# A change to a kernel

A Trainium2 kernel in raw Bass. Each change is traced through the code before it is run; then its result is given, and at the end why.

## The inputs

From the reference program:

~~~python
D_MODEL = 1024
BATCH = 1
SEQ = 1024
DEPTH = 1
N_MIXERS = 2
EPS = 1e-6
ATT_Q_HEADS = 16
ATT_KV_HEADS = 4
ATT_GROUP = ATT_Q_HEADS // ATT_KV_HEADS
ATT_HEAD_DIM = 64
WINDOW = 128
ATT_BLOCK = 128
REL_BUCKETS = 32
REL_MAX_DIST = 128
RET_HEADS = 4
RET_QK_DIM = D_MODEL // RET_HEADS
RET_V_DIM = 2 * RET_QK_DIM
RET_CHUNK = 128
ROPE_BASE = 10000.0
FFN_HIDDEN = -(-8 * D_MODEL // (3 * 256)) * 256
CHUNK = 64
N_MOD = 6
M_HEADS = 4
M_QK_DIM = 128
M_V_DIM = 256
M_QK_WIDTH = M_HEADS * M_QK_DIM
M_V_WIDTH = M_HEADS * M_V_DIM
CONV_WIDTH = 4
A_HEADS = 8
Q_LORA = 384
KV_LORA = 256
QK_NOPE = 128
QK_ROPE = 64
V_HEAD = 128
A_V_WIDTH = A_HEADS * V_HEAD
ROPE_THETA = 10000.0
Q_BLOCK = 128
N_BRANCHES = 2
IN_SIZES = (M_QK_WIDTH, M_QK_WIDTH, M_V_WIDTH, M_V_WIDTH, M_HEADS, M_HEADS,
            Q_LORA, KV_LORA, QK_ROPE, N_BRANCHES * D_MODEL)
D_IN = sum(IN_SIZES)
IN_SPLIT_POINTS = tuple(sum(IN_SIZES[:i + 1]) for i in range(len(IN_SIZES) - 1))
N_GROUPS = 4
def setup_inputs(seed=0):
    out = dict(first_inputs(seed))
    for name, value in second_inputs(seed + 1).items():
        if name != "x":
            out[name + "_2"] = value
    return out
def setup_inputs(seed=0):
    import zlib
    import numpy as np
    out = dict(_drawn_inputs(seed))
    spreads = {}
    factors = {'att_sink': 64.0,
     'mix_norm_pre': 3.931,
     'mix_norm_post': 2.864,
     'ffn_norm_pre': 2.675,
     'ffn_norm_post': 3.423,
     'mod_b_2': 3.458,
     'norm1_g_2': 8.0,
     'conv_b_2': 8.0,
     'igate_b_2': 64.0,
     'fgate_b_2': 7.545,
     'q_norm_g_2': 8.0,
     'kv_norm_g_2': 8.0,
     'w_uq_2': 3.751,
     'norm2_g_2': 5.39,
     'b_group_2': 7.762,
     'b_router_2': 8.0,
     'final_norm_g_2': 7.517}
    for name, (base, spread) in spreads.items():
        noise = np.random.default_rng([zlib.crc32(name.encode()), seed]).standard_normal(out[name].shape)
        drawn = base * np.exp(spread * noise) if base else spread * noise
        out[name] = __import__('jax').numpy.asarray(drawn.astype(out[name].dtype))
    for name, factor in factors.items():
        out[name] = (out[name] * factor).astype(out[name].dtype)
    return out
~~~

## The kernel

This version passes the check below. Parts that the changes do not touch are left out, as marked.

~~~python
from contextlib import ExitStack
import numpy as np
import concourse.bass as bass
from concourse import mybir
F32 = mybir.dt.float32
F32R = mybir.dt.float32r
I32 = mybir.dt.int32
U32 = mybir.dt.uint32
ACT = mybir.ActivationFunctionType
ALU = mybir.AluOpType
AX = mybir.AxisListType
P = 128
D = 1024
KD = D // P
S = 1024
NB = S // P
HALF = 512
EPS = 1e-6
FFN = 2816
KF = FFN // P
KIB = 1024
BASE = 16512
X_AT = BASE
A_AT = X_AT + 32 * KIB
B_AT = A_AT + 64 * KIB
W_AT = B_AT + 64 * KIB
C_AT = W_AT + 24 * KIB
FREE_AT = C_AT + 4 * KIB
# ... lines 29 to 33 left out
        self.psum = ctx.enter_context(nc.psum_tensor("psum", [P, 8, HALF], F32))
        at = C_AT
        self.ones = self.place("ones", [P, P], F32, at)
        self.ident = self.place("ident", [P, P], F32, at + 512)
        self.mod = self.place("mod", [P, 96], F32, at + 1024)
        self.gains = self.place("gains", [P, 8, KD], F32, at + 1408)
        self.act_c = self.place("act_c", [P, 2 * KD], F32, at + 1664)
        self.mod_bias = self.place("mod_bias", [P, 96], F32, at + 1792)
        self.eps = self.place("eps", [P, 1], F32, at + 2176)
        self.x = self.place("x_res", [P, KD, S], F32, X_AT)
    def place(self, name, shape, dt, at):
        return self.nc.alloc_sbuf_tensor_at(name, shape, dt, offset=at)
    def sem(self, name):
        s = self.nc.alloc_semaphore(name=name)
        self.sems.append(s)
        return s
# ... lines 50 to 53 left out
    def weights(self, name, kw, raw_at=None):
        at = W_AT if raw_at else W_AT + 8 * kw
        raw = self.place(name + "_w_raw", [P, 2, kw], F32, raw_at or W_AT)
# ... lines 57 to 61 left out
    def __init__(self, chip, name, w_dram, cond_at, mod_at, places, cols=384):
        self.chip, self.w_dram, self.cond_at, self.mod_at, self.COLS = chip, w_dram, cond_at, mod_at, cols
        self.w = (chip.place(name + "_w0", [P, self.SPLIT, self.COLS], F32, places[0]),
                  chip.place(name + "_w1", [P, KD - self.SPLIT, self.COLS], F32, places[1]))
        self.acc = chip.place(name + "_acc", [P, self.COLS], F32, FREE_AT)
        self.w_in, self.summed, self.turned = (chip.sem(f"{name}_{x}") for x in ("w_in", "summed", "turned"))
    def on_sp(self, sp, t):
        sp.wait_ge(self.summed, KD * t + KD)
        cut = self.SPLIT * self.COLS
        for w, part in zip(self.w, (slice(0, cut), slice(cut, KD * self.COLS))):
            sp.dma_start(w[:].rearrange("p k n -> p (k n)"),
                         self.w_dram[ds(t), :, part].rearrange("s p n -> p (s n)")).then_inc(self.w_in, 16)
# ... lines 74 to 98 left out
        at = self.mod_at
# ... lines 100 to 102 left out
    root, done = (chip.sem(f"{name}_{s}") for s in ("root", "done"))
    sums = chip.psum[:, bank:bank + n // HALF, :].rearrange("p h t -> p (h t)")
    def on_dve(dve):
        dve.wait_ge(root, 1)
        nc.vector.reciprocal(out[:], out[:]).then_inc(done, 1)
        dve.wait_ge(done, 1)
    def on_act(act):
        act.wait_ge(summed, 1)
        nc.scalar.activation(out[:], sums, ACT.Sqrt, scale=1.0 / width, bias=chip.eps[:, 0:1]).then_inc(root, 1)
    return on_dve, on_act
def norm_modulate(chip, name, xs, n_k, n, load_x=None, update=None, gain=None, scale_col=None, shift_col=None,
                  hi=None, lo=None, store_x=None, whole=None, beside=None):
# ... lines 115 to 123 left out
    x_in = [chip.sem(f"{name}_x_in{u}") for u in range(4)]
# ... lines 125 to 254 left out
def gemm(chip, name, w_dram, n_m, n_k, hi, lo, n, banks_read, on_act=None, on_dve=None, on_pool=None,
         on_sp=None, on_pe=None, start=None, end=None, chunks=1, raw_at=None, halves=None):
# ... lines 257 to 384 left out
def project(chip, name, w_dram, n_k, hi, lo, n, y, acc, post_gain, gate_col, chunks=1, raw_at=None, load_x=None, beside=None, halves=None):
    nc = chip.nc
    sq = [chip.place(f"{name}_sq{u}", [P, n], F32, FREE_AT + (5 + 4 * u) * KIB) for u in range(2)]
    coef = chip.place(name + "_coef", [P, KD], F32, FREE_AT + 13 * KIB + 256)
    squared, added, copied, coef_made = (chip.sem(f"{name}_{x}") for x in ("squared", "added", "copied", "coef_made"))
    x_in = chip.sem(name + "_x_in")
    def start_sp(sp):
        if load_x is not None:
            sp.dma_start(chip.x[:], load_x).then_inc(x_in, 16)
# ... lines 394 to 407 left out
    def on_act(act, j, u, sums, used, done):
        act.wait_ge(used, done)
        act.wait_ge(added, 2 * j + u + 1)
        nc.scalar.activation(sq[u][:], sums, ACT.Square).then_inc(squared, 1)
        if gate_col is None:
            nc.scalar.copy(tile_of(y, 2 * j + u), sums).then_inc(copied, 1)
        else:
            nc.scalar.activation(tile_of(y, 2 * j + u), sums, ACT.Identity, scale=coef[:, ds(2 * j + u)]).then_inc(copied, 1)
# ... lines 416 to 422 left out
    def on_dve(dve, j, u, sums, used, done):
        if beside:
            beside.on_dve(nc.vector, 2 * j + u)
        dve.wait_ge(squared, 2 * j + u + 3)
        dve.wait_ge(added, 2 * j + u + 2)
        nc.vector.tensor_tensor(acc[:], acc[:], sq[u][:], ALU.add).then_inc(added, 1)
# ... lines 429 to 446 left out
        silu_made, gated_made, hi_made, lo_made = (chip.sem(f"{nm}_{s}") for s in ("silu", "gated_", "g_hi_made", "g_lo_made"))
        def start_act(act):
            act.sem_inc(silu_made, 1)
        def on_act(act, j, u, sums, used, done):
            if u == 0:
                act.wait_ge(used, done)
                act.wait_ge(gated_made, j + 1)
                nc.scalar.activation(silu[:], sums, ACT.Silu).then_inc(silu_made, 1)
# ... lines 455 to 479 left out
def token_major(chip, pe, a_hi, a_lo, w_hi, w_lo, n_k, width, before, summed, bank=0):
# ... lines 481 to 489 left out
class BandWeights:
    KW = KD * P
    def __init__(self, chip, w_dram):
        self.nc, self.w_dram = chip.nc, w_dram
        self.raw = chip.place("ba_raw", [P, 2, self.KW], F32, B_AT + 24 * KIB)
        self.hi = chip.place("ba_w_hi", [P, 3, self.KW], F32R, W_AT)
        self.lo = chip.place("ba_w_lo", [P, 3, self.KW], F32R, W_AT + 12 * KIB)
        self.w_in = [chip.sem(f"ba_w_in{u}") for u in range(2)]
        self.hi_made, self.lo_made = chip.sem("ba_hi_made"), chip.sem("ba_lo_made")
# ... lines 499 to 509 left out
def opening(chip, A, h_hi, h_lo, v, bias, bias_table_dram, weights):
# ... lines 511 to 513 left out
    SH, SC = 0, KD
# ... lines 515 to 530 left out
    turned = chip.place("bias_turned", [P, AH, BAND], F32, B_AT + 32 * KIB)
# ... lines 532 to 535 left out
    x_in, sc_in, sh_in = ([chip.sem(f"op_{n}_in{u}") for u in range(4)] for n in ("x", "sc", "sh"))
# ... lines 537 to 707 left out
            v_.tensor_copy(bias[:], turned[:, :, ::-1]).then_inc(q["bias"], 1)
def band_attention(chip, weights, sink_dram, h_hi, h_lo, bias, v, y):
# ... lines 710 to 726 left out
    MX, NM, RS, RD = range(4)
# ... lines 728 to 737 left out
        def _(sp):
            sp.dma_start(sinks[:], sink_dram.broadcast_to([P, AH])).then_inc(sink_in, 16)
            with sp.Fori(1, AG) as g:
                for m in range(3):
                    weights.load(sp, g, m)
# ... lines 743 to 888 left out
    def __init__(self, chip, name, y, hi, lo, n_k, slot=0):
        self.nc, self.y, self.hi, self.lo, self.n_k, self.slot = chip.nc, y, hi, lo, n_k, slot
        self.hi_made, self.lo_made = chip.sem(name + "_hi_made"), chip.sem(name + "_lo_made")
    def on_act(self, act):
        for k in range(self.n_k):
            self.nc.scalar.copy(self.hi[:, k, :], self.y[:, k, :]).then_inc(self.hi_made, 1)
    def on_dve(self, dve):
        for k in range(self.n_k):
            dve.wait_ge(self.hi_made, k + 1)
            self.nc.vector.tensor_tensor(self.lo[:, k, :], self.y[:, k, :], self.hi[:, k, :].bitcast(F32),
                                         ALU.subtract).then_inc(self.lo_made, 1)
# ... lines 900 to 907 left out
    copied = chip.sem("lat_copied")
    def on_act(act, j, u, sums, used, done):
        act.wait_ge(used, done)
        nc.scalar.copy(tile_of(lat, 2 * j + u), sums).then_inc(copied, 1)
# ... lines 912 to 916 left out
    turned = chip.place("rk_turned", [P, S], F32, W_AT + 12 * KIB)
    loaded, made, folded = chip.sem("rk_loaded"), chip.sem("rk_made"), chip.sem("rk_folded")
    def on_sp(sp):
        sp.dma_start(table[:], rope_dram).then_inc(loaded, 16)
        sp.dma_start(fold[:], fold_dram).then_inc(loaded, 16)
    def on_dve(dve):
        dve.wait_ge(loaded, 32)
        nc.vector.tensor_tensor(turned[:], lat1, table[:], ALU.mult).then_inc(made, 1)
        dve.wait_ge(folded, 1)
        nc.vector.tensor_copy(key[:], chip.psum[:, 4:6, :].rearrange("p h t -> p (h t)"))
# ... lines 927 to 932 left out
def latent_attention(chip, w_dram, cq, ckv, table, key, y):
    nc = chip.nc
    WQ, WR, WK, WV, WN = 0, Q_K * P, 2 * Q_K * P, (2 * Q_K + KV_K) * P, (2 * Q_K + 2 * KV_K) * P
    raw = chip.place("la_raw", [P, WN], F32, W_AT)
# ... lines 937 to 950 left out
    MX, NM, RS, RD = range(4)
# ... lines 952 to 956 left out
    def two(b):
        return chip.psum[:, b:b + 2, :].rearrange("p h t -> p (h t)")
    with nc.Block() as block:
        @block.sync
        def _(sp):
            with sp.Fori(0, MH) as h:
                sp.wait_ge(lo_made, h + 1)
                sp.dma_start(raw[:], w_dram[ds(h), :, :].rearrange("h p n -> p (h n)")).then_inc(w_in, 16)
        @block.gpsimd
        def _(pool):
            pool.sem_inc(lo_made, 1)
            with pool.Fori(0, MH) as h:
                pool.wait_ge(hi_made, h + 1)
                nc.gpsimd.tensor_tensor(w_lo[:], raw[:], w_hi[:].bitcast(F32), ALU.subtract).then_inc(lo_made, 1)
# ... lines 971 to 1097 left out
XH, XV, TAPS = 4, 2, 4
def gate_rows(chip, gates, bias_dram, rows_dram, g_cols):
    nc = chip.nc
    r = chip.place("gr_rows", [XH, 7, S], F32, B_AT)
    bias = chip.place("gr_bias", [XH, 2], F32, FREE_AT)
    ONE, LI, F, T, B, G, M = range(7)
    g_blocks = chip.place("gr_blocks", [XH * NB, P], F32, FREE_AT + KIB)
    loaded, step, stored, g_in, g_turned = (chip.sem("gr_" + s) for s in ("loaded", "step", "stored", "g_in", "g_turned"))
    with nc.Block() as block:
        @block.sync
        def _(sp):
            sp.dma_start(bias[:], bias_dram).then_inc(loaded, 16)
            sp.wait_ge(step, 14)
            for i, row in enumerate((M, T, G)):
                sp.dma_start(rows_dram[i, :, :], r[:, row, :]).then_inc(stored, 16)
            sp.wait_ge(stored, 48)
            sp.dma_start(g_blocks[:], rows_dram[2, :, :].rearrange("h (n p) -> (h n) p", p=P)).then_inc(g_in, 16)
        @block.tensor
        def _(pe):
            pe.wait_ge(g_in, 16)
            nc.tensor.transpose(chip.psum[:, 0, 0:XH * NB], g_blocks[:], chip.ident[0:XH * NB, 0:XH * NB]).then_inc(g_turned, 1)
# ... lines 1119 to 1150 left out
def mlstm(chip, w_dram, wv_dram, conv_dram, rows_dram, g_cols, h_hi, h_lo, y):
    nc = chip.nc
    KW, VW, NT = KD * P, XV * P, 4
# ... lines 1154 to 1156 left out
    raw = chip.place("ml_raw", [P, 2, KW], F32, X_AT + 4 * KIB)
# ... lines 1158 to 1188 left out
    def two(b):
        return chip.psum[:, b:b + 2, :].rearrange("p h t -> p (h t)")
# ... lines 1191 to 1394 left out
def merge(chip, name, w_dram, h, branch, out, part_dram, last, halves):
    nc = chip.nc
    th = chip.place(name + "_th", [P, S], F32, FREE_AT)
    mix = chip.place(name + "_mix", [P, 2, S], F32, FREE_AT + 4 * KIB)
    part = chip.place(name + "_part", [P, S], F32, FREE_AT + 12 * KIB)
    th_made, mixed, part_in, stored, added = (chip.sem(f"{name}_{x}") for x in ("th_made", "mixed", "part_in", "stored", "added"))
# ... lines 1401 to 1412 left out
    def on_dve(dve, j, u, sums, used, done):
# ... lines 1414 to 1431 left out
    def start_sp(sp):
        if not last:
            sp.sem_inc(stored, 16)
# ... lines 1435 to 1440 left out
def gated_output(chip, w_dram, hi, lo, gate_col, load_x, halves):
# ... lines 1442 to 1444 left out
    sq = [chip.place(f"go_sq{u}", [P, S], F32, FREE_AT + (8 + 4 * u) * KIB) for u in range(2)]
    halved, added, squared, summed = (chip.sem("go_" + x) for x in ("halved", "added", "squared", "summed"))
    x_in = [chip.sem(f"go_x_in{u}") for u in range(2)]
    def start_sp(sp):
        for u in range(2):
            sp.sem_inc(x_in[u], 16)
    def on_sp(sp, j, u):
        m = 2 * j + u
        sp.wait_ge(halves.lo_made, m + 1)
        sp.wait_ge(x_in[u], 16 * j + 16)
        sp.dma_start(tile_of(chip.x, m), load_x[:, ds(m), :].rearrange("p m t -> p (m t)")).then_inc(x_in[u], 16)
    def start_act(act):
        act.sem_inc(summed, 1)
    def on_act(act, j, u, sums, used, done):
        act.wait_ge(added, 2 * j + u + 3)
        act.wait_ge(summed, 2 * j + u + 1)
        nc.scalar.activation(sq[u][:], tile_of(chip.x, 2 * j + u), ACT.Square).then_inc(squared, 1)
# ... lines 1462 to 1467 left out
    def on_dve(dve, j, u, sums, used, done):
# ... lines 1469 to 1473 left out
        dve.wait_ge(summed, 2 * j + u + 1)
        nc.vector.tensor_tensor(acc[:], acc[:], sq[1 - u][:], ALU.add).then_inc(summed, 1)
    gemm(chip, "go", w_dram, KD, KD, hi, lo, S, lambda pe, j, u: pe.wait_ge(added, 2 * j + u + 1),
         on_act=on_act, on_dve=on_dve, on_sp=on_sp, start={"act": start_act, "dve": start_dve, "sp": start_sp}, halves=halves)
    return acc, sq[1]
G, EPG, TOPK, DE = 4, 8, 2, 256
NE = G * EPG
N_MORE = (TOPK * S - NE) // P
# ... lines 1482 to 1489 stand in the diff
    rstd = chip.place("n3_rstd", [P, S], F32, W_AT + 12 * KIB)
    wr = chip.place("ro_wr", [P, KD, N_OUT], F32, W_AT)
    br = chip.place("ro_br", [N_OUT, 1], F32, W_AT + 2 * KIB)
    coef = chip.place("n3_coef", [P, KD], F32, W_AT + 2 * KIB + 64)
    at = W_AT + 3 * KIB
    s8 = chip.place("ro_s8", [P, 16, NB], F32, at)
    g4 = chip.place("ro_g4", [P, 3, NB, G], F32, at + KIB)
    e8 = chip.place("ro_e8", [P, 5, NB, EPG], F32, at + 2 * KIB)
# ... lines 1498 to 1504 stand in the diff
    both = chip.place("ro_both", [P, TOPK, NB, NE], F32, FREE_AT + 9 * KIB)
    blk = chip.place("ro_blk", [P, N_MORE, NE], F32, FREE_AT + 11 * KIB)
# ... lines 1507 to 1510 left out
    at = FREE_AT + 16 * KIB
    iota = chip.place("ro_iota", [P, P], F32, at)
    upper = chip.place("ro_upper", [P, P], F32, at + 512)
    tok = chip.place("ro_tok", [P, TOPK, NB], F32, at + KIB)
    row = chip.place("ro_row", [P, 1], F32, at + KIB + 64)
# ... lines 1516 to 1526 stand in the diff
    def two(b):
        return chip.psum[:, b:b + 2, :].rearrange("p h t -> p (h t)")
# ... lines 1529 to 1532 left out
    with nc.Block() as block:
        @block.sync
        def _(sp):
            sp.dma_start(wr[:].rearrange("p k n -> p (k n)"), wr_dram).then_inc(q["small_in"], 16)
            sp.dma_start(br[:], br_dram).then_inc(q["small_in"], 16)
# ... lines 1538 to 1552 stand in the diff
                nc.gpsimd.iota(tok[:, c, :], pattern=[[TOPK * P, NB]], base=c - TOPK * S, channel_multiplier=TOPK,
# ... lines 1554 to 1561 left out
            pool.wait_ge(q["bits"], 7)
# ... lines 1563 to 1569 stand in the diff
                if t >= 2:
                    pe.wait_ge(q["copied"], t - 1)
# ... lines 1572 to 1575 left out
                mm.then_inc(q["turned"], 1)
            for n in range(2):
# ... lines 1578 to 1586 stand in the diff
                    mm = nc.tensor.matmul(chip.psum[0:N_OUT, 2 + n, :], wr[:, k, :], half(h[:, k, :], n),
# ... lines 1588 to 1593 left out
            mm.then_inc(q["logits"], 1)
# ... lines 1595 to 1614 left out
        def _(act):
            def copy(t):
                act.wait_ge(q["turned"], t + 1)
                i = t - NB
                if i >= 2:
                    act.wait_ge(t_stored[i % 2], 16 * (i // 2))
                nc.scalar.copy(x_tm[:, t, :] if t < NB else tm[:, i % 2, :], two(4 + 2 * (t % 2))).then_inc(q["copied"], 1)
            def whole(n):
                for k in range(KD):
                    act.wait_ge(q["t"], KD * n + k + 1)
                    nc.scalar.activation(half(h[:, k, :], n), tt[k % 4][:], ACT.Identity, scale=coef[:, k:k + 1],
                                         bias=chip.mod[:, shift_col + k:shift_col + k + 1]).then_inc(q["whole"], 1)
            nc.scalar.activation(warm[:], chip.ones[:, 0:1], ACT.Sqrt)
            for n in range(2):
                act.wait_ge(q["summed"], n + 1)
                nc.scalar.activation(half(rstd, n), chip.psum[:, n, :], ACT.Sqrt, scale=1.0 / D, bias=chip.eps[:, 0:1])\
# ... lines 1631 to 1636 stand in the diff
                copy(t)
            whole(1)
            act.wait_ge(q["small_in"], 32)
            for n in range(2):
                act.wait_ge(q["product"], n + 1)
                nc.scalar.activation(half(lgt, n), chip.psum[0:N_OUT, 2 + n, :], ACT.Identity, bias=br[:, 0:1]).then_inc(q["lgt"], 1)
# ... lines 1643 to 1645 left out
            nc.scalar.activation(g4[:, 1, :, :], g4[:, 0, :, :], ACT.Exp).then_inc(q["exps"], 1)
            nc.scalar.activation(s8[:, 7, :], s8[:, 6, :], ACT.Exp).then_inc(q["exps"], 1)
        @block.vector
        def _(dve):
            n_links = [0]
            def link(instruction):
                n_links[0] += 1
                instruction.then_inc(q["link"], 1)
# ... lines 1654 to 1659 stand in the diff
                dve.wait_ge(q["rstd"], n + 1)
                for k in range(KD):
                    if KD * n + k >= 4:
                        dve.wait_ge(q["whole"], KD * n + k - 3)
# ... lines 1664 to 1690 left out
            v.tensor_tensor(m, o32[:, 0, :, :], o32[:, 1, :, :], ALU.add).then_inc(q["m_made"], 1)
# ... lines 1692 to 1697 left out
            v.tensor_tensor(o32[:, 3, :, :], csum[:].rearrange("p e t -> p t e"), m, ALU.subtract).then_inc(q["before"], 1)
# ... lines 1699 to 1701 left out
            dve.sem_inc(q["exps"], 1)
# ... lines 1703 to 1722 left out
            link(v.tensor_reduce(slot[:], both[:].rearrange("p c t e -> p (c t) e"), axis=AX.X, op=ALU.add))
            link(v.tensor_copy(slot_i[:, 0, :], slot[:]))
# ... lines 1725 to 1731 stand in the diff
                link(v.tensor_tensor(of_blk[:, js, :], iota[:, 0:N_BLK].rearrange("p (o n) -> p o n", o=1).broadcast_to(wide),
# ... lines 1733 to 1735 left out
                v.tensor_tensor(of_blk[:, js, :], of_blk[:, js, :], col(tok[:, c, :]).broadcast_to(wide),
                                ALU.mult).then_inc(q["hot"], 1)
# ... lines 1738 to 1741 left out
            v.tensor_copy(more_rows[:], blk_e[:, 1, :])
# ... lines 1743 to 1755 stand in the diff
        order.append(more)
        more += 1
        for _ in range(2):
# ... lines 1759 to 1762 left out
class ExpertWeights:
    CH, GC, DC = 1024, 4, 2
    def __init__(self, chip, gu_dram, d_dram):
# ... lines 1766 to 1768 left out
        self.d_raw = [chip.place(f"ex_d_raw{u}", [P, self.DC * self.CH], F32, at)
                      for u, at in enumerate((A_AT + 48 * KIB, B_AT + 48 * KIB, B_AT + 16 * KIB))]
# ... lines 1771 to 1777 stand in the diff
            engine.wait_ge(more, 16 * (e - NE + 1))
        else:
            engine.wait_ge(own[i % 3], 16 * sum(k % 3 == i % 3 and self.order[k] < NE for k in range(i + 1)))
# ... lines 1781 to 1784 left out
    def load_more_g(self, pool, i, rows):
        pool.indirect_dma_start(out=self.g_raw[i % 3][:], out_offset=None, in_=self.gu_dram[:, :],
                                in_offset=bass.IndirectOffsetOnAxis(ap=rows, axis=0),
                                bounds_check=NE * P - 1, oob_is_err=False).then_inc(self.more_g_in, 16)
    def load_more_d(self, pool, i, rows):
# ... lines 1790 to 1796 stand in the diff
    LAST = N_BLK - 1
# ... lines 1798 to 1804 left out
    sil = chip.place("ex_silu", [P, DE], F32, FREE_AT + 8 * KIB)
    a_tm = chip.place("ex_a", [P, DE], F32, FREE_AT + 9 * KIB)
# ... lines 1807 to 1815 stand in the diff
    def flat(t, i):
# ... lines 1817 to 1826 left out
            engine.wait_ge(q["d_lo_made"], DC * (i - 2))
# ... lines 1828 to 1833 stand in the diff
                    raw.load_g(sp, i, order[i])
# ... lines 1835 to 1856 stand in the diff
                if i + 3 <= LAST and order[i + 3] >= NE:
# ... lines 1858 to 1865 left out
                    store(i - 1)
# ... lines 1867 to 1872 stand in the diff
                pe.wait_ge(x_in[i % 3], 16 * (i // 3 + 1))
# ... lines 1874 to 1878 left out
                mm.then_inc(q["x_turned"], 1)
# ... lines 1880 to 1894 left out
            def down(i):
# ... lines 1896 to 1899 left out
                for n in range(DC):
# ... lines 1901 to 1905 left out
                    mm.then_inc(q["d_used"], 1)
            def turn_a(i):
                pe.wait_ge(q["a_made"], i + 1)
                for n in range(DC):
# ... lines 1910 to 1915 stand in the diff
                if i >= 1:
# ... lines 1917 to 1922 left out
        def _(act):
# ... lines 1924 to 1972 left out
                    copy_out(i - 1)
# ... lines 1974 to 1979 stand in the diff
                dve.wait_ge(q["g_hi_made"], GC * i + n + 1)
# ... lines 1981 to 1989 left out
            def split_a(i):
                dve.wait_ge(q["a_hi_made"], i + 1)
                nc.vector.tensor_tensor(a_lo[:, i % 2, :], psum_a(i), a_hi[:, i % 2, :].bitcast(F32),
                                        ALU.subtract).then_inc(q["a_lo_made"], 1)
            def gated(i):
# ... lines 1995 to 2004 stand in the diff
                    split_a(i - 1)
# ... lines 2006 to 2013 left out
                    split_g(i + 1, 3)
# ... lines 2015 to 2107 stand in the diff
        low = 32 * KIB
        bias_rows = nc.dram_tensor("bias_rows", [AH, HALF], F32).ap()
        x_mid = nc.dram_tensor("x_mid", [P, KD, S], F32).ap()
# ... lines 2111 to 2117 stand in the diff
        h = pair("h1", A_AT)
        bias = chip.place("bias", [P, AH, BAND], F32, X_AT)
# ... lines 2120 to 2161 left out
        squares = gated_output(chip, A["w_out"], merged_s[0], merged_s[1], 64, x_mid,
                     halves=Halves(chip, "me_s", merged, merged_s[0], merged_s[1], KD))
# ... lines 2164 to 2180 stand in the diff
        return w.reshape(chunks, n_k, P, n_m, P).transpose(3, 0, 2, 1, 4).reshape(n_m * chunks, P, n_k * P)
# ... lines 2182 to 2224 left out
    gains = [columns(I[k][0]) for k in ("mix_norm_pre", "mix_norm_post", "ffn_norm_pre", "ffn_norm_post",
# ... lines 2226 to 2246 left out
        "w_route": row_tiles(np.concatenate([I["w_group_2"][0], I["w_router_2"][0]], 1)),
# ... lines 2248 to 2265 left out
~~~

## The check

Each version is built for the chip and then run in the instruction-level simulator with its race detector on. The run must end, and the outputs must be finite and agree with the reference within bounds. A version can fail by a data race, a semaphore race, a deadlock, NaN or inf, wrong values, a read of memory that it has not written, or a refusal by the build. The simulator fills memory that was never written with NaN and refuses most reads of bytes that still belong to an earlier tile. The race detector takes semaphore waits and drains, with what follows from them, as order. Queue order serves between TensorE's matmuls and transposes, except in the row-tile case below; on another engine it does not order a compute instruction's write after an earlier compute instruction's read, whatever the distance. It also counts as data races, when nothing orders them, two engines on one PSUM bank and 32-partition quadrant, reads included; two matmuls from different row tiles of one tiling mode into one bank and quadrant; and two Pool instructions in which different Q7 cores both read or both write the same 16 partitions, the cores being counted from each operand's start partition. A wait on an engine's compute instruction covers its earlier compute instructions. Most reads of SBUF or PSUM bytes last written under another tensor's name are refused, padding included.

## Change 1, to the kernel above

~~~diff
--- before.py
+++ after.py
@@ -1482,8 +1482,8 @@
 N_BLK = NE + N_MORE
 N_OUT = G + NE
 FAR = 1000.0
-def norm_route(chip, gain, scale_col, shift_col, wr_dram, br_dram, h, h_tm_dram, x_tm, weights, more_rows, place_ids, token_ids,
-               xg, raw, squares):
+def norm_route(chip, gain, scale_col, shift_col, wr_dram, br_dram, h, h_tm_dram, x_tm, slot_w, more_rows, token_ids,
+               xg, raw, squares, sums_dram, gate_col, gate_r, weights, in_blk, of_blk):
     nc = chip.nc
     x = chip.x
     tt = [chip.place(f"n3_t{u}", [P, HALF], F32, B_AT + (56 + 2 * u) * KIB) for u in range(4)]
@@ -1498,7 +1498,7 @@
     prod = chip.place("ro_prod", [P, NB, G, EPG], F32, at + 4 * KIB)
     lgt = chip.place("ro_logits_t", [N_OUT, S], F32, W_AT + 8 * KIB)
     o32 = chip.place("ro_o32", [P, 6, NB, NE], F32, FREE_AT)
-    c32 = chip.place("ro_c32", [P, 5, NE], F32, FREE_AT + 6 * KIB)
+    c32 = chip.place("ro_c32", [P, 5, NE], F32, FREE_AT + 14 * KIB)
     n32 = chip.place("ro_n32", [P, 2, NE], I32, FREE_AT + 6 * KIB + 640)
     keep = chip.place("ro_keep", [P, NE, NB], F32, FREE_AT + 7 * KIB)
     csum = chip.place("ro_csum", [P, NE, NB], F32, FREE_AT + 8 * KIB)
@@ -1516,11 +1516,13 @@
     own = chip.place("ro_own", [P, NE], F32, at + KIB + 128)
     beyond = chip.place("ro_beyond", [P, NE], F32, at + KIB + 256)
     warm = chip.place("ro_warm", [P, 1], F32, at + KIB + 384)
-    in_blk = chip.place("ro_in_blk", [P, TOPK * NB, P], F32, X_AT)
-    of_blk = chip.place("ro_of_blk", [P, TOPK * NB, N_BLK], F32, X_AT + 8 * KIB)
+    place_ids = chip.place("ro_place", [P, N_BLK], I32, at + KIB + 480)
+    zero = chip.place("ro_zero", [P, D // 4], F32, at + 2 * KIB)
+    diag = xg[2][:].rearrange("p (k t) -> p k t", k=KD)
     tm = chip.place("ro_tm", [P, 2, D], F32, X_AT + 16 * KIB)
     names = ("small_in", "bits", "coef", "summed", "root", "rstd", "t", "whole", "product", "lgt",
-             "logits", "turned", "copied", "exps", "link", "m_made", "before", "ranked", "hot", "placed")
+             "logits", "turned", "copied", "exps", "link", "m_made", "before", "ranked", "hot", "placed",
+             "zero_made", "zeroed", "cleared", "ids", "diag_made", "spread", "gate_made")
     q = {n: chip.sem("ro_" + n) for n in names}
     t_stored = [chip.sem(f"ro_t_stored{u}") for u in range(2)]
     GL, EL = slice(0, G), slice(G, N_OUT)
@@ -1538,15 +1540,19 @@
             for i in range(2):
                 raw.load_g(sp, i, i)
                 raw.load_d(sp, i, i)
+            sp.wait_ge(q["zero_made"], 1)
+            for c in range(4):
+                sp.dma_start(sums_dram[:, c * (D // 4):(c + 1) * (D // 4)].rearrange("(i p) d -> p i d", p=P),
+                             zero[:].rearrange("p (o d) -> p o d", o=1).broadcast_to([P, NB, D // 4])).then_inc(q["zeroed"], 16)
             for i in range(NB):
                 sp.wait_ge(q["copied"], NB + i + 1)
                 sp.dma_start(h_tm_dram[i * P:(i + 1) * P, :], tm[:, i % 2, :]).then_inc(t_stored[i % 2], 16)
             raw.load_g(sp, 2, 2)
             raw.load_d(sp, 2, 2)
-            for u in range(2):
-                sp.wait_ge(t_stored[u], 16 * NB // 2)
+            sp.wait_ge(q["zeroed"], 64)
         @block.gpsimd
         def _(pool):
+            nc.gpsimd.memset(zero[:], 0.0).then_inc(q["zero_made"], 1)
             nc.gpsimd.iota(iota[:], pattern=[[1, P]], base=0, channel_multiplier=0,
                            allow_small_or_imprecise_dtypes=True).then_inc(q["bits"], 1)
             for c in range(TOPK):
@@ -1563,7 +1569,15 @@
             nc.gpsimd.affine_select(out=upper[:], in_=upper[:], compare_op=ALU.is_gt, fill=0.0, base=0,
                                     pattern=[[1, P]], channel_multiplier=-1).then_inc(q["bits"], 1)
             for u in range(3):
-                nc.gpsimd.memset(xg[u][:], 0.0)
+                if u == 2:
+                    pool.wait_ge(q["spread"], 1)
+                nc.gpsimd.memset(xg[u][:], 0.0).then_inc(q["cleared"], 1)
+            pool.wait_ge(q["cleared"], 3)
+            pool.wait_ge(q["ids"], 2)
+            for u in range(2):
+                pool.wait_ge(t_stored[u], 16 * NB // 2)
+            for i in range(3):
+                raw.gather(nc.gpsimd, i, xg, h_tm_dram, token_ids)
         @block.tensor
         def _(pe):
             def turn(t):
@@ -1578,9 +1592,15 @@
                 nc.tensor.matmul(chip.psum[:, n, :], chip.ones[:], half(squares[0], n), start=True, stop=False)
                 nc.tensor.matmul(chip.psum[:, n, :], chip.ones[:], half(squares[1], n), start=False, stop=True)\
                     .then_inc(q["summed"], 1)
+            pe.wait_ge(q["diag_made"], 1)
+            for n in range(2):
+                mm = nc.tensor.matmul(chip.psum[:, 2 + n, :], chip.ones[:], diag[:, 4 * n:4 * n + 4, :].rearrange("p k t -> p (k t)"),
+                                      start=True, stop=True)
+            mm.then_inc(q["spread"], 1)
             for t in range(4):
                 turn(t)
             pe.wait_ge(q["small_in"], 32)
+            pe.wait_ge(q["gate_made"], 1)
             for n in range(2):
                 for k in range(KD):
                     pe.wait_ge(q["whole"], KD * n + k + 1)
@@ -1631,6 +1651,8 @@
                     .then_inc(q["root"], 1)
             for t in range(2):
                 copy(t)
+            act.wait_ge(q["spread"], 1)
+            nc.scalar.copy(gate_r[:], two(2)).then_inc(q["gate_made"], 1)
             act.wait_ge(q["coef"], 1)
             whole(0)
             for t in range(2, 4):
@@ -1654,6 +1676,9 @@
                 dve.wait_ge(q["link"], n_links[0])
             v = nc.vector
             v.scalar_tensor_tensor(coef[:], chip.mod[:, scale_col:scale_col + KD], 1.0, gain, ALU.add, ALU.mult).then_inc(q["coef"], 1)
+            v.tensor_tensor(diag, chip.ident[:].rearrange("p (o t) -> p o t", o=1).broadcast_to([P, KD, P]),
+                            chip.mod[:, gate_col:gate_col + KD].rearrange("p (k o) -> p k o", o=1).broadcast_to([P, KD, P]),
+                            ALU.mult).then_inc(q["diag_made"], 1)
             for n in range(2):
                 dve.wait_ge(q["root"], n + 1)
                 v.reciprocal(half(rstd, n), half(rstd, n)).then_inc(q["rstd"], 1)
@@ -1725,7 +1750,6 @@
             link(v.tensor_scalar(slot_i[:, 1, :], slot_i[:, 0, :], 7, None, ALU.logical_shift_right))
             link(v.tensor_scalar(slot_i[:, 2, :], slot_i[:, 0, :], P - 1, None, ALU.bitwise_and))
             link(v.tensor_copy(slot_f[:], slot_i[:, 1:3, :]))
-            dve.wait_ge(q["turned"], NB)
             for c in range(TOPK):
                 js = slice(c * NB, (c + 1) * NB)
                 wide = [P, NB, N_BLK]
@@ -1743,13 +1767,13 @@
             dve.wait_ge(q["exps"], 3)
             link(v.tensor_reduce(s8[:, 3, :], g4[:, 1, :, :], axis=AX.X, op=ALU.add))
             link(v.scalar_tensor_tensor(s8[:, 4, :], s8[:, 7, :], 1.0, s8[:, 3, :], ALU.add, ALU.mult))
-            link(v.reciprocal(s8[:, 5, :], s8[:, 4, :]))
-            link(v.tensor_copy(weights[:, :, 0], s8[:, 5, :]))
-            v.tensor_tensor(weights[:, :, 1], s8[:, 5, :], s8[:, 7, :], ALU.mult)
+            link(v.reciprocal(weights[:, 0, :], s8[:, 4, :]))
+            link(v.tensor_tensor(weights[:, 1, :], weights[:, 0, :], s8[:, 7, :], ALU.mult))
             dve.wait_ge(q["placed"], 1)
-            link(v.tensor_scalar(of_blk[:, 0, :], chip.psum[:, 3, 0:N_BLK], float(TOPK * S), None, ALU.add))
-            link(v.tensor_copy(place_ids[:], of_blk[:, 0, :]))
-            v.tensor_scalar(token_ids[:], place_ids[:], 1, None, ALU.logical_shift_right)
+            link(v.tensor_scalar(blk[:, 0:2, :].rearrange("p b e -> p (b e)")[:, 0:N_BLK], chip.psum[:, 3, 0:N_BLK], float(TOPK * S), None, ALU.add))
+            v.tensor_copy(place_ids[:], blk[:, 0:2, :].rearrange("p b e -> p (b e)")[:, 0:N_BLK]).then_inc(q["ids"], 1)
+            dve.wait_ge(q["ids"], 1)
+            v.tensor_scalar(token_ids[:], place_ids[:], 1, None, ALU.logical_shift_right).then_inc(q["ids"], 1)
 def expert_order():
     order, own, more = [0, 1, 2], 3, NE
     while len(order) < N_BLK:
@@ -1771,7 +1795,12 @@
         self.g_in = [chip.sem(f"ex_g_in{u}") for u in range(3)]
         self.d_in = [chip.sem(f"ex_d_in{u}") for u in range(3)]
         self.more_g_in, self.more_d_in = chip.sem("ex_more_g_in"), chip.sem("ex_more_d_in")
+        self.x_in = [chip.sem(f"ex_x_in{u}") for u in range(3)]
         self.order = expert_order()
+    def gather(self, pool, i, xg, h_tm_dram, token_ids):
+        pool.indirect_dma_start(out=xg[i % 3][:], out_offset=None, in_=h_tm_dram[:, :],
+                                in_offset=bass.IndirectOffsetOnAxis(ap=token_ids[:, self.order[i]:self.order[i] + 1], axis=0),
+                                bounds_check=S - 1, oob_is_err=False).then_inc(self.x_in[i % 3], 16)
     def wait_in(self, engine, i, own, more):
         e = self.order[i]
         if e >= NE:
@@ -1790,7 +1819,7 @@
         pool.indirect_dma_start(out=self.d_raw[i % 3][:], out_offset=None, in_=self.d_dram[:, :],
                                 in_offset=bass.IndirectOffsetOnAxis(ap=rows, axis=0),
                                 bounds_check=NE * P - 1, oob_is_err=False).then_inc(self.more_d_in, 16)
-def experts(chip, raw, xg, h_tm_dram, out_dram, more_rows, place_ids, token_ids):
+def experts(chip, raw, xg, h_tm_dram, sums_dram, more_rows, token_ids, slot_w, weights, in_blk, of_blk, combine):
     nc = chip.nc
     CH, GC, DC = raw.CH, raw.GC, raw.DC
     order = raw.order
@@ -1807,9 +1836,11 @@
     a_hi = chip.place("ex_a_hi", [P, 2, DE], F32R, FREE_AT + 10 * KIB)
     a_lo = chip.place("ex_a_lo", [P, 2, DE], F32R, FREE_AT + 12 * KIB)
     names = ("x_turned", "x_hi_made", "x_lo_made", "g_hi_made", "g_lo_made", "g_used", "d_hi_made", "d_lo_made",
-             "d_used", "silu_made", "a_made", "a_turned", "a_hi_made", "a_lo_made", "o_made")
+             "d_used", "silu_made", "a_made", "a_turned", "a_hi_made", "a_lo_made", "o_made",
+             "hot", "weighed")
     q = {n: chip.sem("ex_" + n) for n in names}
-    x_in = [chip.sem(f"ex_x_in{u}") for u in range(3)]
+    x_in = raw.x_in
+    of_blk_w = chip.place("ex_of_blk_w", [P, TOPK * NB, N_BLK], F32, FREE_AT + 8 * KIB)
     stored = [chip.sem(f"ex_stored{u}") for u in range(2)]
     def cols(t, c):
         return t[:, c * CH:(c + 1) * CH]
@@ -1828,6 +1859,7 @@
     with nc.Block() as block:
         @block.sync
         def _(sp):
+            combine.start_sp(sp)
             for i in range(3, N_BLK + 1):
                 if i < N_BLK and order[i] < NE:
                     g_free(sp, i)
@@ -1835,22 +1867,20 @@
                 if i >= 4 and order[i - 1] < NE:
                     d_free(sp, i - 1)
                     raw.load_d(sp, i - 1, order[i - 1])
+            combine.on_sp(sp)
         @block.gpsimd
         def _(pool):
             def gather(i):
-                if i >= 3:
-                    pool.wait_ge(q["x_turned"], i - 2)
-                nc.gpsimd.indirect_dma_start(out=xg[i % 3][:], out_offset=None, in_=h_tm_dram[:, :],
-                                             in_offset=bass.IndirectOffsetOnAxis(ap=token_ids[:, order[i]:order[i] + 1], axis=0),
-                                             bounds_check=S - 1, oob_is_err=False).then_inc(x_in[i % 3], 16)
+                pool.wait_ge(q["x_turned"], i - 2)
+                raw.gather(nc.gpsimd, i, xg, h_tm_dram, token_ids)
             def store(i):
                 pool.wait_ge(q["o_made"], i + 1)
-                nc.gpsimd.indirect_dma_start(out=out_dram[:, :],
-                                             out_offset=bass.IndirectOffsetOnAxis(ap=place_ids[:, order[i]:order[i] + 1], axis=0),
-                                             in_=o[:, i % 2, :], in_offset=None,
-                                             bounds_check=TOPK * S - 1, oob_is_err=False).then_inc(stored[i % 2], 16)
-            for i in range(3):
-                gather(i)
+                if i >= 1:
+                    pool.wait_ge(stored[1 - i % 2], 16 * ((i + 1) // 2))
+                nc.gpsimd.indirect_dma_start(out=sums_dram[:, :],
+                                             out_offset=bass.IndirectOffsetOnAxis(ap=token_ids[:, order[i]:order[i] + 1], axis=0),
+                                             in_=o[:, i % 2, :], in_offset=None, bounds_check=S - 1, oob_is_err=False,
+                                             compute_op=ALU.add).then_inc(stored[i % 2], 16)
             for i in range(N_BLK):
                 if i + 3 <= LAST:
                     gather(i + 3)
@@ -1867,6 +1897,7 @@
             store(LAST)
             pool.wait_ge(stored[0], 16 * ((N_BLK + 1) // 2))
             pool.wait_ge(stored[1], 16 * (N_BLK // 2))
+            pool.sem_inc(combine.ready, 1)
         @block.tensor
         def _(pe):
             def turn_x(i):
@@ -1910,6 +1941,11 @@
                     mm = nc.tensor.transpose(psum_a(i)[:, n * P:(n + 1) * P], a_tm[:, n * P:(n + 1) * P], chip.ident[:])
                 mm.then_inc(q["a_turned"], 1)
             turn_x(0)
+            pe.wait_ge(q["hot"], 1)
+            for i in range(TOPK * NB):
+                mm = nc.tensor.matmul(chip.psum[:, 7, 0:N_BLK], in_blk[:, i, :], of_blk_w[:, i, :],
+                                      start=(i == 0), stop=(i == TOPK * NB - 1))
+            mm.then_inc(q["weighed"], 1)
             turn_x(1)
             for i in range(N_BLK):
                 gate_up(i)
@@ -1974,6 +2010,7 @@
             split_a(LAST)
             split_d(LAST, 1)
             copy_out(LAST)
+            combine.on_act(act)
         @block.vector
         def _(dve):
             def split_g(i, n):
@@ -1995,10 +2032,18 @@
                 dve.wait_ge(q["silu_made"], i + 1)
                 if i >= 1:
                     dve.wait_ge(q["a_turned"], i)
-                nc.vector.tensor_tensor(a_tm[:], chip.psum[:, i % 2, DE:2 * DE], sil[:], ALU.mult).then_inc(q["a_made"], 1)
+                nc.vector.scalar_tensor_tensor(a_tm[:], chip.psum[:, i % 2, DE:2 * DE], slot_w[:, order[i]:order[i] + 1], sil[:],
+                                               ALU.mult, ALU.mult).then_inc(q["a_made"], 1)
+            nc.vector.scalar_tensor_tensor(of_blk_w[:], of_blk[:], 0.0, weights[:].rearrange("p c t -> p (c t)")
+                                           .rearrange("p (t o) -> p t o", o=1).broadcast_to([P, TOPK * NB, N_BLK]),
+                                           ALU.is_lt, ALU.mult).then_inc(q["hot"], 1)
             for n in range(GC):
                 split_g(0, n)
+            dve.wait_ge(q["hot"], 1)
             split_x(0)
+            dve.wait_ge(q["weighed"], 1)
+            nc.vector.tensor_copy(slot_w[:], chip.psum[:, 7, 0:N_BLK]).then_inc(q["weighed"], 1)
+            dve.wait_ge(q["weighed"], 2)
             for i in range(N_BLK):
                 more = i < LAST
                 if i >= 1:
@@ -2015,93 +2060,70 @@
                 split_d(i, 0)
             split_a(LAST)
             split_d(LAST, 1)
-def combine(chip, x_tm, weights, outs_dram, gate_col, final_dram, out_dram):
-    nc = chip.nc
-    gate_r = chip.place("co_gate", [P, D], F32, X_AT)
-    fin_r = chip.place("co_final", [P, D], F32, X_AT + 4 * KIB)
-    diag = chip.place("co_diag", [P, KD, P], F32, X_AT + 8 * KIB)
-    e = chip.place("co_e", [P, 2, TOPK, D], F32, X_AT + 12 * KIB)
-    mixed = chip.place("co_mixed", [P, 2, D], F32, B_AT)
-    y = chip.place("co_y", [P, 2, D], F32, B_AT + 8 * KIB)
-    sq = chip.place("co_sq", [P, D], F32, B_AT + 16 * KIB)
-    st = chip.place("co_stats", [P, 4, NB], F32, B_AT + 20 * KIB)
-    names = ("fin_in", "diag", "spread", "gate_made", "link", "summed", "var", "root", "made")
-    q = {n: chip.sem("co_" + n) for n in names}
-    e_in = [chip.sem(f"co_e_in{u}") for u in range(2)]
-    out_done = [chip.sem(f"co_out{u}") for u in range(2)]
-    with nc.Block() as block:
-        @block.sync
-        def _(sp):
-            sp.dma_start(fin_r[:], final_dram.broadcast_to([P, D])).then_inc(q["fin_in"], 16)
-            for i in range(NB):
-                sp.wait_ge(q["made"], i + 1)
-                sp.dma_start(out_dram[i * P:(i + 1) * P, :], y[:, i % 2, :]).then_inc(out_done[i % 2], 16)
-            for u in range(2):
-                sp.wait_ge(out_done[u], 16 * NB // 2)
-        @block.tensor
-        def _(pe):
-            pe.wait_ge(q["diag"], 1)
-            for h in range(2):
-                mm = nc.tensor.matmul(chip.psum[:, h, :], chip.ones[:], diag[:, 4 * h:4 * h + 4, :].rearrange("p k q -> p (k q)"),
-                                      start=True, stop=True)
-            mm.then_inc(q["spread"], 1)
-        @block.gpsimd
-        def _(pool):
-            for i in range(NB):
-                if i >= 2:
-                    pool.wait_ge(q["link"], 4 * (i - 1))
-                pool.dma_start(e[:, i % 2, :, :].rearrange("p c d -> p (c d)"),
-                               outs_dram[i * TOPK * P:(i + 1) * TOPK * P, :].rearrange("(p c) d -> p (c d)", c=TOPK))\
-                    .then_inc(e_in[i % 2], 16)
-        @block.scalar
-        def _(act):
-            for i in range(NB):
-                act.wait_ge(q["link"], 4 * i + 4)
-                if i >= 1:
-                    act.wait_ge(q["root"], 2 * i)
-                nc.scalar.activation(sq[:], mixed[:, i % 2, :], ACT.Square, accum_out=st[:, 0, i:i + 1]).then_inc(q["summed"], 1)
-                act.wait_ge(q["var"], 2 * i + 1)
-                nc.scalar.activation(st[:, 2, i:i + 1], st[:, 1, i:i + 1], ACT.Sqrt).then_inc(q["root"], 2)
-        @block.vector
-        def _(dve):
-            nc.vector.tensor_tensor(diag[:], chip.ident[:].rearrange("p (o q) -> p o q", o=1).broadcast_to([P, KD, P]),
-                                    chip.mod[:, gate_col:gate_col + KD].rearrange("p (k o) -> p k o", o=1).broadcast_to([P, KD, P]),
-                                    ALU.mult).then_inc(q["diag"], 1)
-            dve.wait_ge(q["spread"], 1)
-            nc.vector.tensor_copy(gate_r[:], chip.psum[:, 0:2, :].rearrange("p h t -> p (h t)")).then_inc(q["gate_made"], 1)
-            dve.wait_ge(q["gate_made"], 1)
-            dve.wait_ge(q["fin_in"], 16)
-            v = nc.vector
-            n_links = [0]
-            def link(instruction):
-                n_links[0] += 1
-                instruction.then_inc(q["link"], 1)
-                dve.wait_ge(q["link"], n_links[0])
-            def mix(i):
-                u = i % 2
-                dve.wait_ge(e_in[u], 16 * (i // 2) + 16)
-                if i >= 2:
-                    dve.wait_ge(q["made"], i - 1)
-                m = mixed[:, u, :]
-                link(v.tensor_scalar(m, e[:, u, 0, :], weights[:, i, 0:1], None, ALU.mult))
-                link(v.scalar_tensor_tensor(m, e[:, u, 1, :], weights[:, i, 1:2], m, ALU.mult, ALU.add))
-                link(v.tensor_tensor(m, m, gate_r[:], ALU.mult))
-                link(v.tensor_tensor(m, m, x_tm[:, i, :], ALU.add))
-            def finish(i):
-                u = i % 2
-                dve.wait_ge(q["summed"], i + 1)
-                v.tensor_scalar(st[:, 1, i:i + 1], st[:, 0, i:i + 1], 1.0 / D, EPS, ALU.mult, ALU.add).then_inc(q["var"], 1)
-                dve.wait_ge(q["root"], 2 * i + 2)
-                v.reciprocal(st[:, 3, i:i + 1], st[:, 2, i:i + 1]).then_inc(q["var"], 1)
-                dve.wait_ge(q["var"], 2 * i + 2)
-                if i >= 2:
-                    dve.wait_ge(out_done[u], 16 * (i // 2))
-                v.scalar_tensor_tensor(y[:, u, :], mixed[:, u, :], st[:, 3, i:i + 1], fin_r[:], ALU.mult, ALU.mult).then_inc(q["made"], 1)
-            mix(0)
-            for i in range(NB):
-                if i + 1 < NB:
-                    mix(i + 1)
-                finish(i)
+            combine.on_dve(dve)
+class Combine:
+    def __init__(self, chip, x_tm, gate_r, sums_dram, final_dram, out_dram):
+        self.chip, self.x_tm, self.gate_r, self.sums_dram, self.final_dram, self.out_dram = \
+            chip, x_tm, gate_r, sums_dram, final_dram, out_dram
+        self.fin_r = chip.place("co_final", [P, D], F32, FREE_AT + 14 * KIB)
+        self.e = chip.place("co_e", [P, NB, D], F32, A_AT + 32 * KIB)
+        self.mixed = chip.place("co_mixed", [P, 2, D], F32, B_AT)
+        self.y = chip.place("co_y", [P, 2, D], F32, B_AT + 8 * KIB)
+        self.sq = chip.place("co_sq", [P, D], F32, B_AT + 16 * KIB)
+        self.st = chip.place("co_stats", [P, 4, NB], F32, B_AT + 20 * KIB)
+        self.warm = chip.place("co_warm", [P, 1], F32, B_AT + 21 * KIB)
+        self.fin_in, self.ready, self.link, self.summed, self.var, self.root, self.made = \
+            (chip.sem("co_" + n) for n in ("fin_in", "ready", "link", "summed", "var", "root", "made"))
+        self.e_in = [chip.sem(f"co_e_in{i}") for i in range(NB)]
+        self.out_done = [chip.sem(f"co_out{u}") for u in range(2)]
+    def start_sp(self, sp):
+        sp.dma_start(self.fin_r[:], self.final_dram.broadcast_to([P, D])).then_inc(self.fin_in, 16)
+    def on_sp(self, sp):
+        sp.wait_ge(self.ready, 1)
+        for i in range(NB):
+            sp.dma_start(self.e[:, i, :], self.sums_dram[i * P:(i + 1) * P, :]).then_inc(self.e_in[i], 16)
+        for i in range(NB):
+            sp.wait_ge(self.made, i + 1)
+            sp.dma_start(self.out_dram[i * P:(i + 1) * P, :], self.y[:, i % 2, :]).then_inc(self.out_done[i % 2], 16)
+        for u in range(2):
+            sp.wait_ge(self.out_done[u], 16 * NB // 2)
+    def on_act(self, act):
+        nc, st = self.chip.nc, self.st
+        nc.scalar.activation(self.warm[:], self.chip.ones[:, 0:1], ACT.Sqrt)
+        for i in range(NB):
+            act.wait_ge(self.link, 2 * i + 2)
+            if i >= 1:
+                act.wait_ge(self.root, 2 * i)
+            nc.scalar.activation(self.sq[:], self.mixed[:, i % 2, :], ACT.Square, accum_out=st[:, 0, i:i + 1]).then_inc(self.summed, 1)
+            act.wait_ge(self.summed, i + 1)
+            nc.scalar.activation(st[:, 2, i:i + 1], st[:, 0, i:i + 1], ACT.Sqrt, scale=1.0 / D, bias=self.chip.eps[:, 0:1])\
+                .then_inc(self.root, 2)
+    def on_dve(self, dve):
+        v, st = self.chip.nc.vector, self.st
+        def mix(i):
+            dve.wait_ge(self.e_in[i], 16)
+            if i >= 2:
+                dve.wait_ge(self.made, i - 1)
+            m = self.mixed[:, i % 2, :]
+            v.tensor_tensor(m, self.e[:, i, :], self.gate_r[:], ALU.mult).then_inc(self.link, 1)
+            dve.wait_ge(self.link, 2 * i + 1)
+            v.tensor_tensor(m, m, self.x_tm[:, i, :], ALU.add).then_inc(self.link, 1)
+            dve.wait_ge(self.link, 2 * i + 2)
+        def finish(i):
+            u = i % 2
+            dve.wait_ge(self.root, 2 * i + 2)
+            v.reciprocal(st[:, 3, i:i + 1], st[:, 2, i:i + 1]).then_inc(self.var, 1)
+            dve.wait_ge(self.var, i + 1)
+            if i >= 2:
+                dve.wait_ge(self.out_done[u], 16 * (i // 2))
+            v.scalar_tensor_tensor(self.y[:, u, :], self.mixed[:, u, :], st[:, 3, i:i + 1], self.fin_r[:], ALU.mult, ALU.mult)\
+                .then_inc(self.made, 1)
+        mix(0)
+        dve.wait_ge(self.fin_in, 16)
+        for i in range(NB):
+            if i + 1 < NB:
+                mix(i + 1)
+            finish(i)
 def two_blocks(nc, A):
     with ExitStack() as ctx:
         chip = Chip(nc, ctx)
@@ -2111,7 +2133,7 @@
         part = nc.dram_tensor("merged_part", [KD, P, S], F32).ap()
         decay_rows = nc.dram_tensor("decay_rows", [3, XH, S], F32).ap()
         h_tm = nc.dram_tensor("h_token_major", [S, D], F32).ap()
-        outs = nc.dram_tensor("expert_out", [TOPK * S, D], F32).ap()
+        sums = nc.dram_tensor("expert_sums", [S, D], F32).ap()
         x_view = A["xT"].rearrange("(k p) t -> p k t", p=P)
         def pair(name, at):
             return (chip.place(name + "_hi", [P, KD, S], F32R, at), chip.place(name + "_lo", [P, KD, S], F32R, at + low))
@@ -2164,17 +2186,20 @@
         chip.renew_semaphores()
         whole = chip.place("h3", [P, KD, S], F32, B_AT)
         x_tm = chip.place("x_tm", [P, NB, D], F32, A_AT)
-        weights = chip.place("route_weights", [P, NB, TOPK], F32, A_AT + 60 * KIB)
-        more_rows = chip.place("more_rows", [P, N_MORE], I32, A_AT + 60 * KIB + 64)
-        place_ids = chip.place("place_ids", [P, N_BLK], I32, A_AT + 61 * KIB)
-        token_ids = chip.place("token_ids", [P, N_BLK], I32, A_AT + 61 * KIB + 256)
+        more_rows = chip.place("more_rows", [P, N_MORE], I32, C_AT + 2304)
+        slot_w = chip.place("slot_weights", [P, N_BLK], F32, C_AT + 2304 + 64)
+        token_ids = chip.place("token_ids", [P, N_BLK], I32, C_AT + 2304 + 256)
+        weights = chip.place("route_weights", [P, TOPK, NB], F32, C_AT + 2304 + 448)
+        in_blk = chip.place("in_blk", [P, TOPK * NB, P], F32, FREE_AT)
+        of_blk = chip.place("of_blk", [P, TOPK * NB, N_BLK], F32, W_AT + 8 * KIB)
+        gate_r = chip.place("gate_row", [P, D], F32, A_AT + 60 * KIB)
         raw = ExpertWeights(chip, A["w_experts_gu"], A["w_experts_d"])
         xg = [chip.place(f"ex_xg{u}", [P, D], F32, at)
               for u, at in enumerate((W_AT + 16 * KIB, W_AT + 20 * KIB, A_AT + 56 * KIB))]
-        norm_route(chip, chip.gains[:, 5, :], 80, 72, A["w_route"], A["b_route"], whole, h_tm, x_tm, weights, more_rows,
-                   place_ids, token_ids, xg, raw, squares)
-        experts(chip, raw, xg, h_tm, outs, more_rows, place_ids, token_ids)
-        combine(chip, x_tm, weights, outs, 88, A["final_gain"], A["out"])
+        norm_route(chip, chip.gains[:, 5, :], 80, 72, A["w_route"], A["b_route"], whole, h_tm, x_tm, slot_w, more_rows,
+                   token_ids, xg, raw, squares, sums, 88, gate_r, weights, in_blk, of_blk)
+        experts(chip, raw, xg, h_tm, sums, more_rows, token_ids, slot_w, weights, in_blk, of_blk,
+                Combine(chip, x_tm, gate_r, sums, A["final_gain"], A["out"]))
 def layouts(I):
     def feature_tiles(w, chunks=1):
         n_k, n_m = w.shape[0] // P // chunks, w.shape[1] // P
~~~

### Trace

1. Inventory in diff order.
 - `norm_route` signature: new arguments for sums, gate and slot weights.
 - `c32` moves to FREE_AT+14 KiB.
 - `in_blk` and `of_blk` leave X_AT. `place_ids`, `zero` and `diag` (a view of `xg[2]`) are added, with seven new semaphores.
 - SP: four DMAs of zeros into `sums_dram`, semaphore `zeroed`. The `t_stored` waits leave SP.
 - Pool: `zero` memset, `cleared`, waits for `ids` and `t_stored`, three gathers.
 - PE: two matmuls of `diag` into banks 2 and 3 (`spread`), and a wait for `gate_made`.
 - ACT: copy of banks 2 and 3 to `gate_r`.
 - DVE: `diag` product; the wait `q["turned"], NB` goes; `weights` become [P,2,8]; `blk` serves as scratch; `ids` counts 1 and 2.
 - `ExpertWeights`: `x_in` and `gather`.
 - `experts`: accumulating stores, `of_blk_w`, bank 7 matmuls, `slot_w`, combine hooks.
 - `Combine`: replaces the block `combine`; buffers `fin_r`, `e`, `mixed`, `y`, `sq`, `st`, `warm`.
 - `two_blocks`: new addresses.

2. Small tensors in the constants page. N_MORE = 2016 // 128 = 15 and N_BLK = 47. `more_rows` is bytes 2304..2364, `slot_w` 2368..2556, `token_ids` 2560..2748, `weights` 2752..2816. `eps` ends at 2180 and the page at 4096. With padding to 32 bytes the neighbours still do not touch.

3. Top of memory. FREE_AT = 16512 + 188*1024 = 209024. `zero` starts at FREE_AT+18 KiB and takes 1024 bytes, ending at 209024 + 19456 = 228480. The partition holds 224 KiB = 229376, so 896 bytes remain.
 `place_ids` is at 17 KiB+480..668, past `warm` at 384 and below `zero`.

4. Does `in_blk` at FREE_AT, 16*128*4 = 8 KiB, destroy something still needed? It covers `o32` (0..6 KiB), `n32` and `keep` (7..8 KiB). `slot` is reduced from `both` under a `link` before the one-hots are made, and DVE waits after each link. `c32`, moved out of that span, is 640 bytes at 14 KiB. `squares[1]` is FREE_AT+12..16 KiB, so `c32` lands on it; the uses of `c32` are not printed. The small routing tensors near 13 KiB are left out too, so their distance from `c32` cannot be computed.

5. `of_blk` is 3008 bytes at W_AT+8 KiB, over `lgt` (8..12 KiB). The logits were transposed by PE before DVE could rank anything. `rstd` starts at 12 KiB and `xg[0]` at 16 KiB. The removed wait for `turned` protected X_AT from the transposes of `x`; neither one-hot buffer is there now. Its reason has gone with it.

6. Gate row. DVE writes `diag` into `xg[2]` (A_AT+56..60 KiB) and increments `diag_made`. PE waits, runs two 512-column matmuls into banks 2 and 3, and increments `spread` on the last. Pool has `if u == 2: pool.wait_ge(q["spread"], 1)` before clearing it. ACT waits for `spread`, then `nc.scalar.copy(gate_r[:], two(2))` increments `gate_made`. PE has `pe.wait_ge(q["gate_made"], 1)` before logits reuse the banks.
 Could ACT and PE block each other? ACT's copies 0 and 1 need only turns 0 and 1; turn 2 needs copied 1, and turn 3 needs copied 2, which copy 1 gives. There is no cycle.

7. Early gathers. Pool waits for `cleared` 3, `ids` 2 and `t_stored[u]` 64 each, so the clears, indices and all eight token-major stores have landed. `ids` is DVE only, 1 then 2. Block 2 waits on the same `x_in` semaphores.
 Zero stores: four increments of 16, and SP waits for 64, their full sum. Accumulates begin only in the following Block.

8. Slot weights. `tok` for c=1, last block and partition is 1-2048+1792+254 = -1, so every hot entry is negative and `is_lt` 0 recovers the mark; cold entries are -0.0 and give 0. Column j = c*8+t matches the flattened [TOPK, NB] weights. Empty slots give id 2048 and token 1024, above bounds S-1, so they are skipped.
 `weighed` reaches 1 by PE and 2 by DVE after DVE's wait for 1, so neither wait is ambiguous. `of_blk_w` spans FREE_AT+8..10.94 KiB, over `sil`, `a_tm` and part of `a_hi`. PE issues those matmuls before `gate_up(0)`, whose completion stands ahead of the first activation. The bank used by `turn_x(1)` is not printed, so it cannot be compared with bank 7.

9. Accumulating stores. The Trainium skill's DMA page says an accumulate reads and later writes its destination with nothing holding the bytes, and that indices in one DMA must be unique.
 - Trip 1 waits for `stored[0]` 16, trip 2 for `stored[1]` 16, trip 3 for `stored[0]` 32, trip 46 for `stored[1]` 16*23: always the count of stores on the other parity. Each store starts after its predecessor.
 - A block serves one expert, and a token's two choices are distinct experts, so its tokens do not repeat.
 - The issuer is Pool, which accumulation requires.
 The order is complete.

10. `Combine` memory. `fin_r` is FREE_AT+14..18 KiB, after `a_lo` (12..14). `mixed`, `y`, `sq` and `st` lie in B_AT, over raw buffers no longer used once `ready` is raised; `pool.sem_inc(combine.ready, 1)` follows both full `stored` waits.
 Now `self.e = chip.place("co_e", [P, NB, D], F32, A_AT + 32 * KIB)`: 8*1024*4 = 32 KiB per partition, so A_AT+32..64 KiB. Tile i is at A_AT+(32+4i) KiB: tile 0 32..36, tile 3 44..48, tile 6 56..60, tile 7 60..64.
 `gate_r = chip.place("gate_row", [P, D], F32, A_AT + 60 * KIB)` is 4 KiB, 60..64. Tile 7 is the same bytes as `gate_r`.

11. Is `gate_r` finished before tile 7 arrives? SP waits only for `ready`, then issues all eight loads with no wait between them. DVE's `mix(0)` waits for `e_in[0]` 16 and reads `self.gate_r[:]`.
 - The load of tile 7 signals `e_in[7]`, which only `mix(7)` waits for.
 - So reads in `mix(0)` to `mix(3)` and the write of tile 7 have no order in either direction. Queue order by itself does not supply one: the skill's DMA page says the ordering a kernel author has is the completion semaphore, and up to `mix(3)` DVE waits for none that shows tile 7's load done.
 - `mix(7)` is ordered after the load, but multiplies tile 7 by itself, reading `gate_row` from bytes last written as `co_e`.

12. Does any rewrite restore `gate_r`? Its only writer is the ACT copy in `norm_route`; `Combine` holds no other. The old block also kept its gate row (X_AT..+4 KiB) apart from its two `e` slots (X_AT+12 KiB up). Nothing closes this overlap.

13. Remaining places. ACT's `sq` reuse waits for `root` 2*i, and `root` i follows `summed` i. `y[:, u]` waits for `out_done[u]` 16*(i//2), and `mixed` for `made` i-1. These counts hold.

14. Weighing. The overlap of `co_e` tile 7 with `gate_row` is met on every schedule. The unordered pair of `mix(0)`'s read and tile 7's DMA write comes first and should be reported as a data race. The foreign-name read is certain by `mix(7)`, and would be named first only if tile 7 has landed before an early mix and that check is made ahead of the race check. Wrong values would follow if neither stopped the run. The forecast is a data race, with the refused read as the near alternative.

Verdict before the run: it fails with a data race (chance of passing: 3 in 100).

### Result

The version failed with a data race.

~~~text
RaceCondition: Single-core race (core 0)
READ(gate_row_11008) without proper synchronization with prior op WRITE(co_e_11601) that updates co_e_in7 to 16, but this READ only waited on co_e_in7 >= 0 since its last clear or decrement (23 increments before that are not counted). The prior op is SDMA packets on HWDGE queue of SP (qSPDynamicHW) engines 0,1,2,3,4,5,6,7,8,9,10,11,12,13,14,15 (#397 on engine 0).
Prior Instruction I-11747 :  SP DMACopy out=[dt.float32@co_e_11601_set+7168:[[8192, 128], [1, 1024]]] in=[dt.float32@expert_sums_set+917504:[[1024, 128], [1, 1024]]] queue=qSPDynamicHW mode=Copy oob_is_err=True cce_op=AluOpType.bypass single_packet=False ant_dge_precooked=True  update:S[co_e_in7]+=16
Current Instruction I-17195 : DVE TensorTensor wait:S[co_e_in0]>=16 out=[dt.float32@co_mixed_11602_set:[[2048, 128], [1, 1024]]] in=[dt.float32@co_e_11601_set:[[8192, 128], [1, 1024]], dt.float32@gate_row_11008_set:[[1024, 128], [1, 1024]]] op=AluOpType.mult  update:S[co_link]++1
~~~

## Trying a fix

Step 11 found this: the message's SP write of `co_e` at +7168 is tile 7, which signals `co_e_in7`, while the DVE read of `gate_row` in `mix(0)` waits only for `co_e_in0` >= 16. A repair must keep every tile below A_AT+60 KiB, even with `gate_r` live.

~~~diff
--- before.py
+++ after.py
@@ -2067,5 +2067,5 @@
             chip, x_tm, gate_r, sums_dram, final_dram, out_dram
         self.fin_r = chip.place("co_final", [P, D], F32, FREE_AT + 14 * KIB)
-        self.e = chip.place("co_e", [P, NB, D], F32, A_AT + 32 * KIB)
+        self.e = chip.place("co_e", [P, NB - 1, D], F32, A_AT + 32 * KIB)
         self.mixed = chip.place("co_mixed", [P, 2, D], F32, B_AT)
         self.y = chip.place("co_y", [P, 2, D], F32, B_AT + 8 * KIB)
@@ -2082,5 +2082,7 @@
         sp.wait_ge(self.ready, 1)
         for i in range(NB):
-            sp.dma_start(self.e[:, i, :], self.sums_dram[i * P:(i + 1) * P, :]).then_inc(self.e_in[i], 16)
+            if i >= NB - 1:
+                sp.wait_ge(self.link, 2 * (i - NB + 1) + 1)
+            sp.dma_start(self.e[:, i % (NB - 1), :], self.sums_dram[i * P:(i + 1) * P, :]).then_inc(self.e_in[i], 16)
         for i in range(NB):
             sp.wait_ge(self.made, i + 1)
@@ -2106,5 +2108,5 @@
                 dve.wait_ge(self.made, i - 1)
             m = self.mixed[:, i % 2, :]
-            v.tensor_tensor(m, self.e[:, i, :], self.gate_r[:], ALU.mult).then_inc(self.link, 1)
+            v.tensor_tensor(m, self.e[:, i % (NB - 1), :], self.gate_r[:], ALU.mult).then_inc(self.link, 1)
             dve.wait_ge(self.link, 2 * i + 1)
             v.tensor_tensor(m, m, self.x_tm[:, i, :], ALU.add).then_inc(self.link, 1)
~~~

Seven tiles end at A_AT+60 KiB, where `gate_r` starts. Tile 7 reuses slot 0 after `link` reaches 1, the increment of the multiply in `mix(0)` that reads tile 0. That multiply needs only `e_in[0]`, issued earlier on SP, so no cycle forms. Each tile keeps its own semaphore. The remaining risk is a fault the race hid: the rest of `Combine` or the output values, neither checked before; the printed counts hold. Chance of passing: 88 in 100.

The patched version passed the check.

The run confirms that seven slots below `gate_r`, the last load waiting on `link`, satisfy the check; no chip ran the patched version. It cures the fault and keeps the change's purpose. What it gives up is tile 7's load before the multiply in `mix(0)`. The cause's "must keep every tile below A_AT+60 KiB" is too strong: moving `gate_r` to bytes that no tile covers would remove the overlap too.

## Why change 1 failed

Bytes still to be read may be overwritten only after their last read. The full count of a DMA's semaphore shows that its data has landed, as the Trainium skill's DMA page states. That count comes after the overwrite, so waiting for `e_in[7]` could not have saved the gate row: every mix, `mix(7)` included, still has to read it.

A chip would be harmed: by `mix(7)` the gate operand is tile 7's own sums, and earlier mixes can read overwritten bytes. Before the change, `co_gate` at X_AT ended 8 KiB below `co_e`.

The trace in hindsight. The forecast was right, for the right cause. Steps 10 and 11 decided it. The result also settles the order left open in step 14: the race was named before any refused read. The "do not touch" of step 2 should be "do not overlap": padded to 32 bytes, `more_rows`, `slot_w` and `token_ids` end exactly where the next tensor begins, at 2368, 2560 and 2752. Step 10 leaves out `warm` at B_AT+21 KiB, inside the third buffer of `d_raw` (B_AT+16..24 KiB), which ACT writes without a wait for `ready`.

The closings in step 4 (places near 13 KiB, uses of `c32`), step 5 (logits transposed before ranking), step 8 (completion of `gate_up(0)` ahead of the first activation, and the bank of `turn_x(1)`), step 9 (one expert per block, two distinct experts per token) and step 10 (`mixed` and `y` over raw buffers) rest on left-out lines. The patched version keeps those lines, which shows only that the checker accepts them.

To carry over. When a change enlarges a buffer, moves it, or gives another buffer a life across blocks, work out the byte range of every tile, the last one included, against each buffer still to be read. Then check that the ranges are disjoint, or that the write to the shared bytes is ordered after the last read of the old contents. A read that waits on the semaphore of the overwriting tile is ordered, but it finds the new bytes.
